# A change to a kernel

A Trainium2 kernel in raw Bass. Each change is traced through the code before it is run; then its result is given, and at the end why.

## The inputs

From the reference program:

~~~python
D_MODEL = 1024
BATCH = 1
SEQ = 1024
DEPTH = 1
DEC_BATCH = 8
DEC_SEQ = 16
PAST_LEN = 256
CHUNK = 64
MIX_WIDTH = D_MODEL
M_HEADS = 4
R_HEADS = 4
M_WIDTH = MIX_WIDTH // 2
R_WIDTH = MIX_WIDTH - M_WIDTH
M_DH = M_WIDTH // M_HEADS
R_DH = R_WIDTH // R_HEADS
IN_WIDTH = 4 * M_WIDTH + 2 * M_HEADS + 4 * R_WIDTH
I_OFF = 4 * M_WIDTH
F_OFF = I_OFF + M_HEADS
ROPE_BASE = 10000.0
PEER_HEADS = 8
PEER_NKEYS = 128
PEER_NEXP = PEER_NKEYS * PEER_NKEYS
PEER_DQ = 256
PEER_TOPK = 16
PEER_BLOCK = 128
LN_EPS = 1e-5
HEAD_EPS = 1e-6
ALPHA = (2.0 * DEPTH) ** 0.25
BETA = (8.0 * DEPTH) ** -0.25
kernel_name = "hymba_mlstm_retention_peer_stream_step"
F32 = jnp.float32
_drawn_inputs = setup_inputs
def setup_inputs(seed: int = 0) -> dict:
    key = jax.random.key(seed)
    ks = jax.random.split(key, 24)
    nrm = lambda k, shp, s: jax.random.normal(k, shp, F32) * s
    D = D_MODEL
    b_in = nrm(ks[10], (DEPTH, IN_WIDTH), 0.02)
    b_in = b_in.at[:, F_OFF:F_OFF + M_HEADS].add(jnp.linspace(3.0, 6.0, M_HEADS))
    w_in = nrm(ks[9], (DEPTH, D, IN_WIDTH), D ** -0.5)
    vcols = jnp.zeros((IN_WIDTH,), F32).at[2 * M_WIDTH:3 * M_WIDTH].set(1.0)
    vcols = vcols.at[F_OFF + M_HEADS + 2 * R_WIDTH:F_OFF + M_HEADS + 3 * R_WIDTH].set(1.0)
    w_in = w_in * (1.0 + (BETA - 1.0) * vcols)
    return {
        "x_prompt": nrm(ks[0], (BATCH, SEQ, D), 1.0),
        "x_sample": nrm(ks[1], (DEC_BATCH, DEC_SEQ, D), 1.0),
        "c_prompt": nrm(ks[2], (BATCH, D), 1.0),
        "c_sample": nrm(ks[3], (DEC_BATCH, D), 1.0),
        "state_mlstm_C": nrm(ks[4], (DEPTH, DEC_BATCH, M_HEADS, M_DH, M_DH), 0.1),
        "state_mlstm_n": nrm(ks[5], (DEPTH, DEC_BATCH, M_HEADS, M_DH), 0.5),
        "state_mlstm_m": nrm(ks[6], (DEPTH, DEC_BATCH, M_HEADS), 0.5),
        "state_ret_S": nrm(ks[7], (DEPTH, DEC_BATCH, R_HEADS, R_DH, R_DH), 0.1),
        "w_ada": nrm(ks[8], (DEPTH, D, 6 * D), D ** -0.5),
        "b_ada": nrm(ks[11], (DEPTH, 6 * D), 0.02),
        "w_in": w_in,
        "b_in": b_in,
        "head_g": 1.0 + nrm(ks[12], (DEPTH, MIX_WIDTH), 0.02),
        "w_out": nrm(ks[13], (DEPTH, MIX_WIDTH, D), BETA * MIX_WIDTH ** -0.5),
        "ln1_g": 1.0 + nrm(ks[14], (DEPTH, D), 0.02),
        "ln1_b": nrm(ks[15], (DEPTH, D), 0.02),
        "w_pq": nrm(ks[16], (DEPTH, D, PEER_HEADS * PEER_DQ), D ** -0.5),
        "sub_keys": nrm(ks[17], (DEPTH, 2, PEER_NKEYS, PEER_DQ // 2), (PEER_DQ // 2) ** -0.5),
        "expert_u": nrm(ks[18], (DEPTH, PEER_NEXP, D), D ** -0.5),
        "expert_v": nrm(ks[19], (DEPTH, PEER_NEXP, D), BETA * PEER_HEADS ** -0.5),
        "ln2_g": 1.0 + nrm(ks[20], (DEPTH, D), 0.02),
        "ln2_b": nrm(ks[21], (DEPTH, D), 0.02),
    }
def setup_inputs(seed=0):
    import zlib
    import numpy as np
    out = dict(_drawn_inputs(seed))
    spreads = {}
    factors = {'head_g': 63.976, 'ln2_g': 24.513, 'ln2_b': 23.392}
    for name, (base, spread) in spreads.items():
        noise = np.random.default_rng([zlib.crc32(name.encode()), seed]).standard_normal(out[name].shape)
        drawn = base * np.exp(spread * noise) if base else spread * noise
        out[name] = __import__('jax').numpy.asarray(drawn.astype(out[name].dtype))
    for name, factor in factors.items():
        out[name] = (out[name] * factor).astype(out[name].dtype)
    return out
~~~

## The kernel

This version passes the check below. Parts that the changes do not touch are left out, as marked.

~~~python
from contextlib import ExitStack
import concourse.bass as bass
from concourse import mybir
F32 = mybir.dt.float32
U32 = mybir.dt.uint32
F32R = mybir.dt.float32r
ALU = mybir.AluOpType
ACT = mybir.ActivationFunctionType
AX = mybir.AxisListType.X
P = 128
D = 1024
KC = D // P
SEQ, SEQS, SLEN = 1024, 8, 16
NP = SEQ // P
NB = NP + 1
SB = NB - 1
# ... lines 17 to 25 left out
ALPHA = 2.0 ** 0.25
# ... lines 27 to 35 left out
HC = 2 * PH
# ... lines 37 to 78 left out
    ds = [np.where(lows.T, np.exp(lg[h] * np.maximum(diff, 0)), 0) for h in range(H)]
# ... lines 80 to 86 left out
class Order:
    def __init__(self, eng):
        self.eng, self.sem = eng, OWN[eng.engine]
        self.restart()
    def link(self, ins):
        self.n += 1
        ins.then_inc(self.sem, 1)
        self.eng.wait_ge(self.sem, self.n)
    def restart(self):
        self.eng.sem_clear(self.sem)
        self.n = 0
def alone(eng):
    eng.sem_inc(TICK[eng.engine], 1)
TICK, OWN = {}, {}
def build(nc, a, o):
    with ExitStack() as top:
        def sem(name):
            return top.enter_context(nc.semaphore(name))
        def dram(name, shape):
            return nc.dram_tensor(name, shape, F32).ap()
        for eng in (nc.scalar, nc.vector, nc.gpsimd):
            TICK[eng.engine] = sem(f"tick_{len(TICK)}")
        for eng in (nc.vector, nc.gpsimd):
            OWN[eng.engine] = sem(f"order_{len(OWN)}")
        mod_d = dram("mod_d", [9, 6 * D])
        x1_d = dram("x1_d", [NTOK, D])
# ... lines 113 to 125 left out
        with ExitStack() as late:
# ... lines 127 to 129 left out
            with nc.sbuf_tensor("h2T", [P, KC, TD + P], F32) as h2T:
# ... lines 131 to 133 left out
            acc = keep("acc", [P, NB, D])
# ... lines 135 to 138 left out
def load_mod_rows(eng, dst, mod_d, part, b, done):
    cols = slice(part * D, (part + 1) * D)
    if b < NP:
        eng.dma_start(dst, mod_d[0, cols].partition_broadcast(P)).then_inc(done, 16 * SEQS)
    else:
        for s in range(SEQS):
            eng.dma_start(dst[s * SLEN:(s + 1) * SLEN, :],
                          mod_d[1 + s, cols].partition_broadcast(SLEN)).then_inc(done, 16)
def modulation_phase(nc, a, sem, mod_d, cst, ones, const):
# ... lines 148 to 151 left out
    with ExitStack() as ctx:
        def sb(name, shape):
            return ctx.enter_context(nc.sbuf_tensor(name, shape, F32))
# ... lines 155 to 160 left out
        cps = ctx.enter_context(nc.psum_tensor("cps", [P, KC, 9], F32))
        mps = ctx.enter_context(nc.psum_tensor("mod_ps", [9, 2, WCOL], F32))
# ... lines 163 to 205 left out
        def _(pe):
            pe.wait_ge(silu_done, 1)
            pe.wait_ge(in_loaded, 64)
            for k in range(KC):
                mm = pe.transpose(cps[:, k, :], c9[:, k * P:(k + 1) * P], ident[0:9, 0:9])
            mm.then_inc(cT_ps, 1)
            pe.wait_ge(cT_done, 1)
            for c in range(NCB):
# ... lines 214 to 216 left out
                for k in range(KC):
                    mm = pe.matmul(mps[:, c % 2, :], cT[:, k, :], wa[:, c % NBUF, k, :],
                                   start=(k == 0), stop=(k == KC - 1))
                mm.then_inc(prod_done, 1)
def mixer_phase(nc, a, o, sem, mod_d, cst, ones, const, hB, gB):
    _, _, C_p, n_p, m_p, S_p, C_s, n_s, m_s, S_s = o
    ident = const("ident")
    with ExitStack() as ctx:
        def sb(name, shape):
            return ctx.enter_context(nc.sbuf_tensor(name, shape, F32))
        def ps(name, shape):
            return ctx.enter_context(nc.psum_tensor(name, shape, F32))
# ... lines 229 to 234 left out
        G = {n: sb("g_" + n, [P, NB, H]) for n in
# ... lines 236 to 245 left out
        with ExitStack() as c2:
            def sb2(name, shape):
                return c2.enter_context(nc.sbuf_tensor(name, shape, F32))
            NX = 4
            xb = sb2("xb", [P, NX, D])
            sh, sc = sb2("sh", [P, D]), sb2("sc", [P, D])
            st, mv, sd, rs = sb2("st", [P, 2, 2, 6]), sb2("mv", [P, 2, 2]), sb2("sd", [P, 2, 1]), sb2("rs", [P, 2, 1])
            x_in = [sem(f"a_x{i}") for i in range(NX)]
            rows_in = sem("a_rows")
            var_ready, sd_ready, h_ready, hT_ps, hT_done = (sem("a_var"), sem("a_sd"), sem("a_h"), sem("a_hTp"),
# ... lines 256 to 266 left out
            def _(sp):
                for b in range(NB):
# ... lines 269 to 274 left out
                    if b == 1:
                        sp.dma_start(wg[:, :, :], a["w_in"][0, :, GATE0:RET0].rearrange("(k p) n -> p k n", p=P)
                                     ).then_inc(g_in, 16)
                        sp.dma_start(bg[:, :], a["b_in"][0, GATE0:RET0].partition_broadcast(P)).then_inc(g_in, 16)
                        for q in range(SEQS):
                            sp.dma_start(G["mp"][q * SLEN:(q + 1) * SLEN, SB, :],
                                         a["state_mlstm_m"][0, q, :].partition_broadcast(SLEN)).then_inc(g_in, 16)
                sp.dma_start(tab[:, :], a["consts"][:, NKEEP:NCONST]).then_inc(rows_in, 16)
                sp.wait_ge(h_ready, NP)
                sp.wait_ge(rows_in, 16 * (2 * SEQS + 1))
                load_mod_rows(sp, sh[:, :], mod_d, 0, SB, rows_in)
                load_mod_rows(sp, sc[:, :], mod_d, 1, SB, rows_in)
                sp.wait_ge(rows_in, 16 * (4 * SEQS + 1))
            @block.scalar
            def _(act):
                for b in range(NB):
                    act.wait_ge(var_ready, b + 1)
                    act.activation(sd[:, b % 2, :], mv[:, b % 2, 1:2], ACT.Sqrt).then_inc(sd_ready, 1)
# ... lines 293 to 296 left out
            def _(dve):
                own = Order(dve)
                def stats(b):
                    dve.wait_ge(x_in[b % NX], 16 * (b // NX + 1))
                    for i in range(2):
                        ins = dve.bn_stats(st[:, b % 2, i, :], xb[:, b % NX, i * 512:(i + 1) * 512])
                    own.link(ins)
                    own.link(dve.bn_aggr(mv[:, b % 2, :], st[:, b % 2, :, :]))
                    dve.tensor_scalar(mv[:, b % 2, 1:2], mv[:, b % 2, 1:2], LN_EPS, None, ALU.add).then_inc(var_ready, 1)
                stats(0)
                for b in range(NB):
# ... lines 308 to 319 stand in the diff
                    pe.wait_ge(hT_done, b + 1)
                    for k in range(KC):
                        mm = pe.matmul(gps[:, b, :], hT[:, k, b * P:(b + 1) * P], wg[:, k, :],
                                       start=(k == 0), stop=(k == KC - 1))
                    return mm
                for b in range(NB):
                    pe.wait_ge(h_ready, b + 1)
                    if b >= 2:
                        pe.wait_ge(hT_done, b - 1)
                    for k in range(KC):
                        mm = pe.transpose(hold[b % 2][k // 4][:, k % 4, :], xb[:, b % NX, k * P:(k + 1) * P], ident)
                    mm.then_inc(hT_ps, 1)
                    if b == 2:
                        pe.wait_ge(g_in, 16 * (2 + SEQS))
                    if b >= 2:
                        gate_product(b - 2)
                for b in range(NB - 2, NB):
                    mm = gate_product(b)
                mm.then_inc(gate_ps, 1)
        with ExitStack() as c2:
# ... lines 340 to 360 left out
            def _(pe):
# ... lines 362 to 373 left out
                pe.matmul(ends[:, SB, :], const("last", P, P), bR[:, SB, :], start=True, stop=True).then_inc(end_ps, 1)
# ... lines 375 to 378 left out
            def _(act):
# ... lines 380 to 382 left out
                act.activation(g["t"], g["t"], ACT.Ln, bias=1.0).then_inc(ln_ready, 1)
# ... lines 384 to 442 left out
        with ExitStack() as c2:
            def sb2(name, shape):
                return c2.enter_context(nc.sbuf_tensor(name, shape, F32))
# ... lines 446 to 461 left out
            w_in_ = [sem(f"c_w{i}") for i in range(2)]
            cs_in = [sem(f"c_cs{i}") for i in range(2)]
            z_done, z_taken, z_ready = sem("c_z"), sem("c_zt"), sem("c_zr")
# ... lines 465 to 481 left out
            def rounds(eng, body):
                for grp in range(2):
                    with eng.Fori(0, H // 2) as i:
                        body(grp, i)
# ... lines 486 to 492 left out
            def _(sp):
                def body(grp, i):
                    for hh in range(2):
                        head = 4 * grp + 2 * i + hh
                        h = 2 * i + hh
                        sp.wait_ge(z_done, NB * (head + 1))
                        sp.wait_ge(z_taken, NB * (head + 1))
                        for dst, src in weights(hh, grp, h):
                            sp.dma_start(dst, src).then_inc(w_in_[hh], 16)
                        sp.wait_ge(state_free[hh], 2 * grp + i + 1)
                        src = a["state_ret_S"] if grp else a["state_mlstm_C"]
                        sp.dma_start(Cs[:, hh, :, 0:DH],
                                     src[0, :, bass.ds(h, 1), :, :].rearrange("b h d e -> d (b h) e")
                                     ).then_inc(cs_in[hh], 16)
                        if not grp:
                            sp.dma_start(Cs[:, hh, :, DH:VW],
                                     a["state_mlstm_n"][0, :, bass.ds(h, 1), :].rearrange("b h d -> d (b h)").unsqueeze(2),
                                     allow_slow_non_contiguous=True).then_inc(cs_in[hh], 16)
# ... lines 511 to 521 left out
                def body(grp, i):
                    for hh in range(2):
                        n = 36 * grp + 18 * i + NB * hh
                        h = 2 * i + hh
                        oc, on, ocs, ons = (S_p, n_p, S_s, n_s) if grp else (C_p, n_p, C_s, n_s)
                        pool.wait_ge(c_ready, n + NP + 1)
                        alone(pool)
                        pool.dma_start(oc[0, 0, bass.ds(h, 1), :, :].rearrange("h d e -> d (h e)"), C[:, hh, 0:DH]
                                       ).then_inc(stored[hh], 16)
                        if not grp:
                            pool.dma_start(n_p[0, 0, bass.ds(h, 1), :].rearrange("h d -> d h"), C[:, hh, DH:VW],
                                           allow_slow_non_contiguous=True).then_inc(stored[hh], 16)
                        pool.wait_ge(c_ready, n + NB + 1)
                        alone(pool)
                        pool.dma_start(ocs[0, :, bass.ds(h, 1), :, :].rearrange("b h d e -> d (b h) e"),
                                       Cs[:, hh, :, 0:DH]).then_inc(stored[hh], 16)
                        if not grp:
                            pool.dma_start(n_s[0, :, bass.ds(h, 1), :].rearrange("b h d -> d (b h)").unsqueeze(2),
                                           Cs[:, hh, :, DH:VW], allow_slow_non_contiguous=True).then_inc(stored[hh], 16)
                        pool.wait_ge(stored[hh], stores_before(grp, i + 1))
                        pool.sem_inc(state_free[hh], 1)
# ... lines 543 to 596 left out
                def body(grp, i):
                    project(grp, i, 0)
                    for j in range(STEPS):
                        if j + 1 < STEPS:
                            project(grp, i, j + 1)
                        small(grp, i, j)
                rounds(pe, body)
            @block.scalar
            def _(act):
                act.wait_ge(zeroed, 3)
                def body(grp, i):
                    for j in range(STEPS):
                        n = 36 * grp + 18 * i + j
                        hh, b, pb = j // NB, j % NB, j % 2
                        head = 4 * grp + 2 * i + hh
                        vw = DH if grp else VW
                        act.wait_ge(qk_done, n + 1)
                        if b == SB:
                            for s in range(SEQS):
                                act.activation(qTs[:, s, s * SLEN:(s + 1) * SLEN], qk_ps[:, 0, s * SLEN:(s + 1) * SLEN],
                                               ACT.Copy)
                        act.activation(qT[:, :, :], qk_ps[:, 0:2, :], ACT.Copy).then_inc(qk_copied, 1)
                        if not grp:
                            act.wait_ge(mrow_done, n + 1)
                            alone(act)
                            act.activation(dm[:, :], m_ps[:, 0, :], ACT.Exp,
                                           bias=G["a"][:, b, bass.ds(2 * i + hh, 1)]).then_inc(dm_ready, 1)
                        act.activation(gB[:, b, bass.ds(head * DH, DH)], zc[:, pb, 2 * DH:3 * DH],
                                       ACT.Copy)
                        act.wait_ge(num_done, n + 1)
                        act.wait_ge(c_ready, n + 1)
                        alone(act)
                        scale = (const("interR", H * (b == SB), H)[:, bass.ds(2 * i + hh, 1)] if grp
                                 else G["inter"][:, b, bass.ds(2 * i + hh, 1)])
                        act.activation(xo[:, 0:vw], xo_ps[:, 0:vw], ACT.Copy, scale=scale).then_inc(inter_ready, 1)
                rounds(act, body)
            @block.vector
            def _(dve):
# ... lines 635 to 703 left out
                def body(grp, i):
                    own.restart()
                    for j in range(STEPS):
                        step(grp, i, j)
                rounds(dve, body)
def output_phase(nc, a, sem, mod_d, x1_d, h2_d, const, hB, gB):
    ident = const("ident")
    NH = 2 * H
    with ExitStack() as ctx:
        def sb(name, shape):
            return ctx.enter_context(nc.sbuf_tensor(name, shape, F32))
        wo = sb("wo", [P, KC, D])
        hg, l1g, l1b = sb("hg", [P, D]), sb("l1g", [P, D]), sb("l1b", [P, D])
        g1, sc2, sh2 = sb("g1", [P, D]), sb("sc2", [P, D]), sb("sh2", [P, D])
        xb = sb("xo_x", [P, 2, D])
        y = sb("y", [P, D])
        eps = sb("eps", [P, 2])
        yT = sb("yT", [P, KC, P])
        x1 = sb("x1", [P, 2, D])
        h2 = sb("h2", [P, 2, D])
        st, mv, sd = sb("st3", [P, NH, 6]), sb("mv3", [P, NH, 2]), sb("sd3", [P, NH])
        st2, mv2, sd2 = sb("st32", [P, 2, 6]), sb("mv32", [P, 2]), sb("sd32", [P, 1])
        tps = [ctx.enter_context(nc.psum_tensor(f"t3{i}", [P, 4, P], F32)) for i in range(2)]
        ops = [ctx.enter_context(nc.psum_tensor(f"o3{i}", [P, D], F32)) for i in range(2)]
        w_in_, rows_in, x_in = sem("d_w"), sem("d_rows"), [sem("d_x0"), sem("d_x1")]
# ... lines 729 to 731 left out
        eps_ready, var_ready, sd_ready = sem("d_eps"), sem("d_var"), sem("d_sd")
        x1_ready, h2_ready = sem("d_x1r"), sem("d_h2")
# ... lines 734 to 753 left out
        def _(pool):
# ... lines 755 to 762 left out
            for b in range(NB):
# ... lines 764 to 766 left out
                pool.wait_ge(h2_ready, b + 1)
                pool.dma_start(x1_d[rows, :], x1[:, b % 2, :]).then_inc(stored[b % 2], 16)
# ... lines 769 to 772 left out
        def _(act):
            def root(n, dst, var, which):
                act.wait_ge(var_ready, n)
                act.activation(dst, var, ACT.Sqrt, bias=eps[:, which:which + 1]).then_inc(sd_ready, 1)
# ... lines 777 to 783 left out
            for b in range(NB):
                act.activation(gB[:, b, MW:D], gB[:, b, MW:D], ACT.Silu).then_inc(sig_ready, 1)
            act.wait_ge(eps_ready, 2)
# ... lines 787 to 801 left out
        def _(pe):
            for b in range(NB):
                pe.wait_ge(y_ready, b + 1)
                for k in range(KC):
                    mm = pe.transpose(tps[k // 4][:, k % 4, :], y[:, k * P:(k + 1) * P], ident)
                mm.then_inc(yT_ps, 1)
                pe.wait_ge(yT_done, b + 1)
                if b == 0:
                    pe.wait_ge(w_in_, 64)
                if b >= 2:
                    pe.wait_ge(x1_ready, b - 1)
                for c in range(2):
                    for k in range(KC):
                        mm = pe.matmul(ops[b % 2][:, c * 512:(c + 1) * 512], yT[:, k, :],
                                       wo[:, k, c * 512:(c + 1) * 512], start=(k == 0), stop=(k == KC - 1))
                mm.then_inc(o_done, 1)
        @block.vector
        def _(dve):
            own = Order(dve)
            asked = [0]
            def ask(ins):
                asked[0] += 1
                ins.then_inc(var_ready, 1)
                return asked[0]
            def stats(src):
                for i in range(2):
# ... lines 828 to 837 stand in the diff
                own.link(ins)
                for h in range(NH):
                    ins = dve.bn_aggr(mv[:, h, :], st[:, h, :])
                return ask(ins)
            def heads(n, b):
                dve.wait_ge(sd_ready, n)
                own.link(dve.reciprocal(sd[:, :], sd[:, :]))
                if b >= 1:
                    dve.wait_ge(yT_ps, b)
                for h in range(NH):
                    cols = slice(h * DH, (h + 1) * DH)
                    ins = dve.tensor_scalar(y[:, cols], hB[:, b, cols], mv[:, h, 0:1], sd[:, h:h + 1],
                                            ALU.subtract, ALU.mult)
# ... lines 851 to 856 left out
            for b in range(NB):
                xv, hv = x1[:, b % 2, :], h2[:, b % 2, :]
                if b >= 2:
                    dve.wait_ge(stored[b % 2], 32 * (b // 2))
                dve.wait_ge(rows_in, 16 * (3 if b < NP else 6) * SEQS)
                dve.wait_ge(o_done, b + 1)
                own.link(dve.tensor_tensor(hv, ops[b % 2][:, :], g1[:, :], ALU.mult))
                dve.wait_ge(x_in[b % 2], 16 * (b // 2 + 1))
                ins = dve.scalar_tensor_tensor(hv, xb[:, b % 2, :], ALPHA, hv, ALU.mult, ALU.add)
                ins.then_inc(x1_ready, 1)
                dve.wait_ge(x1_ready, b + 1)
# ... lines 868 to 882 stand in the diff
    QUADS = P // 4
    with ExitStack() as ctx:
        def sb(name, shape, dt=F32):
            return ctx.enter_context(nc.sbuf_tensor(name, shape, dt))
        wq = sb("wq", [P, KC, HC * P])
        keysT = sb("keysT", [P, 2, P])
        h2 = sb("r_h2", [P, D])
        qT = sb("r_qT", [P, HC, P])
        S, S2 = sb("r_S", [P, HC, NK]), sb("r_S2", [P, HC, NK])
# ... lines 892 to 894 left out
        sv, si, sif = sb("sv", [P, HC, TOPK]), sb("si", [P, HC, TOPK], U32), sb("sif", [P, HC, TOPK])
# ... lines 896 to 905 left out
        qps = [ctx.enter_context(nc.psum_tensor(f"q4{i}", [P, 4, P], F32)) for i in range(2)]
        sps = ctx.enter_context(nc.psum_tensor("s4", [P, HC, NK], F32))
        wps = [ctx.enter_context(nc.psum_tensor(f"w4{i}", [P, 4, NK], F32)) for i in range(2)]
        w_in_, keys_in, kT_ps, kT_done = [sem(f"r_w{i}") for i in range(4)], sem("r_keys"), sem("r_kTp"), sem("r_kT")
        blk_in, h2T_ps, h2T_done, q_ps, q_done, s_ps, s_done, s_free = (
# ... lines 911 to 916 left out
            [sem("r_ws0"), sem("r_ws1")])
        block = ctx.enter_context(nc.Block())
        def rounds(eng, body):
            body(0, 1, True, False)
            with eng.Fori(1, ND) as b:
# ... lines 922 to 929 stand in the diff
        def _(sp):
            sp.dma_start(keys, a["sub_keys"][0].rearrange("c n d -> n c d")).then_inc(keys_in, 16)
            sp.dma_start(h2[:, :], h2_d[0:P, :]).then_inc(blk_in, 16)
            for j in range(4):
                cols = slice(4 * j * P, 4 * (j + 1) * P)
                sp.dma_start(wq[:, :, cols], a["w_pq"][0, :, cols].rearrange("(k p) n -> p k n", p=P)
                             ).then_inc(w_in_[j], 16)
            sp.wait_ge(h2T_ps, 1)
            sp.dma_start(h2[:, :], h2_d[P:2 * P, :]).then_inc(blk_in, 16)
            def body(b, slot, dense, table):
                if not (isinstance(b, int) and b + 2 >= NB):
                    sp.wait_ge(h2T_ps, b + 2)
                    sp.dma_start(h2[:, :], h2_d[bass.ds((b + 2) * P, P), :]).then_inc(blk_in, 16)
                if table:
                    for half in range(2):
                        sp.wait_ge(w_done, QUADS * (b - 1) + QUADS // 2 * (half + 1))
                        sp.dma_start(weight_d[:, :, bass.ds((b - 1) * P + half * HP, HP)].rearrange("i j t -> j i t"),
                                     stage[:, half, :, :]).then_inc(w_stored[half], 16)
            rounds(sp, body)
# ... lines 949 to 951 left out
        def _(pe):
            def front(b, slot, q):
                if q == 0:
                    pe.wait_ge(blk_in, 16 * b + 16)
                if q < 2:
                    for k in range(4):
                        at = (4 * q + k) * P
# ... lines 959 to 974 stand in the diff
                    if g == 0:
                        pe.wait_ge(q_done, 4 * b + 4)
                        pe.wait_ge(s_done, b)
                    for hc in range(4 * g, 4 * g + 4):
                        mm = pe.matmul(sps[:, hc, :], qT[:, hc, :], keysT[:, hc % 2, :], start=True, stop=True)
                    if g == 3:
                        mm.then_inc(s_ps, 1)
            pe.wait_ge(keys_in, 16)
            for c in range(2):
                mm = pe.transpose(qps[0][:, c, :], keys[:, c, :], ident)
# ... lines 985 to 992 stand in the diff
                    if table:
                        n = QUADS * (b - 1) + q
                        pe.wait_ge(hotJ_ready, n + 1)
                        pe.wait_ge(hotJ3_ready, n + 1)
                        pe.wait_ge(hotI_ready, n + 1)
                        if q >= 2:
                            pe.wait_ge(w_done, n - 1)
                        for t in range(4):
                            mm = pe.matmul(wps[q % 2][:, t, :], hotJ[:, q % 2, t, :], hotI[:, q % 2, t, :],
                                           start=True, stop=True)
                        mm.then_inc(w_ps, 1)
                    if slot is not None:
                        front(b + 1, slot, q)
                if dense:
                    pe.wait_ge(pick_ready, b + 1)
                    for c in range(3):
                        mm = pe.transpose(qps[0][:, c, :], pick[:, c, :], ident)
                    mm.then_inc(pickT_ps, 1)
                    pe.wait_ge(pickT_done, b + 1)
                    pe.wait_ge(w_done, QUADS * b)
            rounds(pe, body)
        @block.scalar
        def _(act):
            def front(b, slot, q):
                if q == 1:
                    act.wait_ge(h2T_ps, b + 1)
                    alone(act)
# ... lines 1020 to 1028 stand in the diff
                act.wait_ge(s_ps, b + 1)
                act.wait_ge(s_free, b)
                alone(act)
                for i in range(2):
                    cp = act.activation(S[:, 8 * i:8 * i + 8, :], sps[:, 8 * i:8 * i + 8, :], ACT.Copy)
                cp.then_inc(s_done, 1)
            act.wait_ge(kT_ps, 1)
            act.activation(keysT[:, :, :], qps[0][:, 0:2, :], ACT.Copy).then_inc(kT_done, 1)
# ... lines 1037 to 1039 left out
            def scaled(b, q):
                act.wait_ge(hotI_raw, QUADS * (b - 1) + q + 1)
                for t in range(4 * q, 4 * q + 4):
                    hot = hotI[:, q % 2, t % 4, :]
                    ins = act.activation(hot, hot, ACT.Copy, scale=pickT[:, 2, t:t + 1])
                ins.then_inc(hotI_ready, 1)
            def body(b, slot, dense, table):
                for q in range(QUADS):
                    if q == EXP0:
                        act.wait_ge(tv_ready, b + 1)
                        act.activation(gate, gate, ACT.Exp).then_inc(gexp, 1)
                    if table:
                        for nxt in ((0, 1) if q == 0 else (q + 1,)):
                            if nxt < QUADS:
                                scaled(b, nxt)
                        if q % (QUADS // 2) == 0:
                            act.wait_ge(w_stored[q // (QUADS // 2)], 16 * (b - 1))
                            alone(act)
                        act.wait_ge(w_ps, QUADS * (b - 1) + q + 1)
                        at = 4 * q % HP
                        act.activation(stage[:, 4 * q // HP, :, at:at + 4].rearrange("j i t -> j t i"),
                                       wps[q % 2][:, :, :], ACT.Copy).then_inc(w_done, 1)
                    if slot is not None:
                        front(b + 1, slot, q)
                if slot is not None:
                    scores(b + 1)
                if dense:
                    act.wait_ge(pickT_ps, b + 1)
                    act.activation(pickT[:, :, :], qps[0][:, 0:3, :], ACT.Copy).then_inc(pickT_done, 1)
# ... lines 1069 to 1083 left out
        def _(dve):
# ... lines 1085 to 1104 left out
            def body(b, slot, dense, table):
                own.restart()
                quads = iter(range(QUADS))
                def hot(count):
                    for q in range(QUADS):
                        if not table or count == 0:
                            return
                        q = next(quads, None)
                        if q is None:
                            return
                        count -= 1
                        if q == 0:
                            dve.wait_ge(pickT_done, b)
                        if q >= 2:
                            dve.wait_ge(w_ps, QUADS * (b - 1) + q - 1)
                        dve.tensor_scalar(hotJ[:, q % 2, 3, :], iota, pickT[:, 1, 4 * q + 3:4 * q + 4], None,
                                          ALU.is_equal).then_inc(hotJ3_ready, 1)
                        dve.tensor_tensor(hotI[:, q % 2, :, :], iota.unsqueeze(1).broadcast_to([P, 4, NK]),
                                          pickT[:, 0, 4 * q:4 * q + 4].unsqueeze(2).broadcast_to([P, 4, NK]),
                                          ALU.is_equal).then_inc(hotI_raw, 1)
                selections = [0]
                def between():
# ... lines 1127 to 1133 stand in the diff
                dve.tensor_copy(sif[:, :, :], si[:, :, :])
                v = sv[:, :, :].rearrange("p (h c) k -> p h c k", c=2)
                f = sif[:, :, :].rearrange("p (h c) k -> p h c k", c=2)
                shape = [P, PH, TOPK, TOPK]
                for dst, i0, i1, nj in ((cand[:, :, 0:4 * TOPK], 0, 4, TOPK), (cand[:, :, 4 * TOPK:NC], 4, TOPK, 4)):
                    part_shape = [P, PH, i1 - i0, nj]
                    ins = dve.tensor_tensor(dst.rearrange("p h (i j) -> p h i j", j=nj),
                                            v[:, :, 0, i0:i1].unsqueeze(3).broadcast_to(part_shape),
                                            v[:, :, 1, 0:nj].unsqueeze(2).broadcast_to(part_shape), ALU.add)
                own.link(ins)
                top16(tv, ti, cand, spare, PH, between)
                dve.tensor_tensor(gate, tv[:, :, :], tv[:, :, 0:1].broadcast_to([P, PH, TOPK]),
                                  ALU.subtract).then_inc(tv_ready, 1)
                hot(1)
# ... lines 1148 to 1153 left out
                own.link(dve.scalar_tensor_tensor(i, j, -12.0, i, ALU.add, ALU.max))
                own.link(dve.tensor_scalar(t, i, 4.0, 48.0, ALU.mult, ALU.add))
                own.link(dve.scalar_tensor_tensor(t, i, 16.0, t, ALU.mult, ALU.min))
                own.link(dve.tensor_tensor(j, place, t, ALU.subtract))
# ... lines 1158 to 1174 left out
                dve.sem_inc(s_free, 1)
# ... lines 1176 to 1187 left out
                dve.sem_inc(pick_ready, 1)
            dve.memset(experts[:, NG:NG + 1, :], 0)
            rounds(dve, body)
def expert_phase(nc, a, sem, h2_d, weight_d, const, h2T, h2T_parts, experts, gates, acc):
    ident = const("ident")
    GS = 4
    RS = NK // NG
# ... lines 1195 to 1197 left out
    NU = len(UNITS)
    VB = 4
    HT = TD // 2
    with ExitStack() as ctx:
        def sb(name, shape, dt=F32):
            return ctx.enter_context(nc.sbuf_tensor(name, shape, dt))
# ... lines 1204 to 1214 left out
        tps = ctx.enter_context(nc.psum_tensor("t5", [P, KC, P], F32))
        aps = [ctx.enter_context(nc.psum_tensor(f"a5{i}", [P, HT], F32)) for i in range(2)]
        vps = [ctx.enter_context(nc.psum_tensor(f"v5{i}", [P, 512], F32)) for i in range(VB)]
# ... lines 1218 to 1223 left out
        used = sem("x_used")
        block = ctx.enter_context(nc.Block())
        @block.sync
        def _(sp):
            with sp.Fori(0, NG) as g:
                sp.wait_ge(used, 2 * SLOTS * g)
                sp.dma_start(h2, h2_d[bass.ds(g * P + TD, P), :].rearrange("t (k p) -> t k p", p=P)).then_inc(h2_in, 16)
                for s in range(RS):
                    n, par = RS * g + s, s % 2
# ... lines 1233 to 1257 left out
        def _(pe):
            def products(g, s, lo, hi):
                gp = (s // GS + 1) % 2
                for u in range(lo, hi):
# ... lines 1262 to 1264 left out
                    for q in range(GS):
                        if u == 0:
                            pe.wait_ge(w_ready, 2 * RS * g + 2 * GS * (s // GS) + 2 * q + 2)
                        mm = pe.matmul(vps[(NU * (s // GS) + u) % VB][:, :], w[:, gp, q, t * P:(t + 1) * P],
# ... lines 1269 to 1274 left out
            with pe.Fori(0, NG) as g:
                for s in range(RS):
                    n, par = RS * g + s, s % 2
                    pe.wait_ge(u_in[par], 16 * (RS // 2) * g + 16 * (s // 2 + 1))
                    pe.wait_ge(u_lo, n)
                    for k in range(KC):
                        mm = pe.transpose(tps[:, k, :], ub[:, par, k * P:(k + 1) * P], ident)
# ... lines 1282 to 1286 left out
                    for c in range(2):
                        pe.wait_ge(gelu_done, 2 * n + c + 1)
                        for up, hp in ((0, 0), (0, 1), (1, 0)):
                            if c == 0 and up:
                                pe.wait_ge(u_lo, n + 1)
                            for k in range(KC):
                                mm = pe.matmul(aps[c][:, :], uT[:, up, k, :], hT[hp][:, k, c * HT:(c + 1) * HT],
# ... lines 1294 to 1298 left out
        def _(act):
            act.sem_inc(gelu_done, 2)
            act.activation(hT[0][:, :, :], h2T[:, :, 0:TD], ACT.Copy).then_inc(hi_done, 1)
            with act.Fori(0, NG) as g:
                for s in range(RS):
                    n, par = RS * g + s, s % 2
# ... lines 1305 to 1316 left out
        def _(dve):
            own = Order(dve)
            def take(g, s, u):
                t, h = UNITS[u]
                dve.wait_ge(v_ps, NU * (RS // GS) * g + NU * (s // GS) + u + 1)
                dst = acc[:, t, h * 512:(h + 1) * 512]
                dve.tensor_tensor(dst, vps[(NU * (s // GS) + u) % VB][:, :], dst, ALU.add).then_inc(v_taken, 1)
            def gathered(g, k):
# ... lines 1325 to 1332 left out
                dst = acc[:, bass.ds(g + ND, 1), :]
                src = ring[:, r:r + 1, :]
                if k == SLOTS:
                    dve.tensor_scalar(dst, src, wk, None, ALU.mult).then_inc(used, 1)
                else:
                    dve.wait_ge(used, 2 * SLOTS * g + k + RING)
                    dve.scalar_tensor_tensor(dst, src, wk, dst, ALU.mult, ALU.add).then_inc(used, 1)
# ... lines 1340 to 1345 left out
            dve.memset(acc[:, 0:ND, :], 0.0).then_inc(v_taken, VB)
            dve.sem_inc(uT_ps, 2)
# ... lines 1348 to 1350 left out
            with dve.Fori(0, NG) as g:
                own.restart()
                dve.tensor_copy(ev[:, :].unsqueeze(1), experts[:, bass.ds(g, 1), :]).then_inc(ev_ready, 1)
                dve.wait_ge(h2_in, 16 * g + 16)
                for s in range(RS):
                    n, par = RS * g + s, s % 2
                    if s == RS // 2:
                        dve.wait_ge(used, 2 * SLOTS * g + SLOTS + RING)
                        alone(dve)
                        dve.tensor_copy(eu[:, :].unsqueeze(1), experts[:, bass.ds(g + 1, 1), :]).then_inc(eu_ready, 1)
                        dve.wait_ge(wgelu_done, g + 1)
                        alone(dve)
                        own.link(dve.tensor_tensor(wgt[:, :].unsqueeze(1), wgt[:, :].unsqueeze(1),
                                                   gates[:, bass.ds(g, 1), :], ALU.mult))
                    dve.wait_ge(uT_done, n + 1)
                    dve.tensor_tensor(uT[:, 1, :, :], tps[:, :, :], uT[:, 0, :, :].bitcast(F32), ALU.subtract
# ... lines 1367 to 1372 left out
                    for c in range(2):
                        cols = slice(c * HT, (c + 1) * HT)
                        if c == 0:
                            dve.wait_ge(wt_in[par], 16 * (RS // 2) * g + 16 * (s // 2 + 1))
                        dve.wait_ge(gelu_done, 2 * n + c + 3)
                        dve.tensor_tensor(w[:, s // GS % 2, s % GS, cols], ga[:, cols], wt[:, par, cols], ALU.mult
                                          ).then_inc(w_ready, 1)
            for u in range(NU):
                take(NG, 0, u)
            dve.wait_ge(used, 2 * SLOTS * NG + RING)
# ... lines 1383 to 1475 stand in the diff
_OUTS = [(1, SEQ, D), (SEQS, SLEN, D), (1, 1, H, DH, DH), (1, 1, H, DH), (1, 1, H), (1, 1, H, DH, DH),
         (1, SEQS, H, DH, DH), (1, SEQS, H, DH), (1, SEQS, H), (1, SEQS, H, DH, DH)]
def kernel(**inputs):
    import numpy as np
    import concourse.bacc as bacc
# ... lines 1481 to 1492 left out
~~~

## The check

Each version is built for the chip and then run in the instruction-level simulator with its race detector on. The run must end, and the outputs must be finite and agree with the reference within bounds. A version can fail by a data race, a semaphore race, a deadlock, NaN or inf, wrong values, a read of memory that it has not written, or a refusal by the build. The simulator fills memory that was never written with NaN and refuses most reads of bytes that still belong to an earlier tile.

## Change 1, to the kernel above

~~~diff
--- before.py
+++ after.py
@@ -308,12 +308,11 @@
                     if b + 1 < NB:
                         stats(b + 1)
                     xv = xb[:, b % NX, :]
+                    dve.wait_ge(rows_in, 16 * (2 * SEQS if b < NP else 4 * SEQS + 1))
+                    own.link(dve.scalar_tensor_tensor(xv, xv, mv[:, b % 2, 0:1], sc[:, :], ALU.subtract, ALU.mult))
                     dve.wait_ge(sd_ready, b + 1)
                     own.link(dve.reciprocal(rs[:, b % 2, :], sd[:, b % 2, :]))
-                    own.link(dve.tensor_scalar(xv, xv, mv[:, b % 2, 0:1], rs[:, b % 2, :], ALU.subtract, ALU.mult))
-                    dve.wait_ge(rows_in, 16 * (2 * SEQS if b < NP else 4 * SEQS + 1))
-                    own.link(dve.tensor_tensor(xv, xv, sc[:, :], ALU.mult))
-                    dve.tensor_tensor(xv, xv, sh[:, :], ALU.add).then_inc(h_ready, 1)
+                    dve.scalar_tensor_tensor(xv, xv, rs[:, b % 2, :], sh[:, :], ALU.mult, ALU.add).then_inc(h_ready, 1)
             @block.tensor
             def _(pe):
                 def gate_product(b):
@@ -828,10 +827,11 @@
                     ins = dve.bn_stats(st2[:, i, :], src[:, i * 512:(i + 1) * 512])
                 own.link(ins)
                 return ask(dve.bn_aggr(mv2[:, :], st2[:, :, :]))
-            def normalise(n, dst, src):
+            def normalise(n, dst, src, scale, shift):
+                own.link(dve.scalar_tensor_tensor(dst, src, mv2[:, 0:1], scale[:, :], ALU.subtract, ALU.mult))
                 dve.wait_ge(sd_ready, n)
                 own.link(dve.reciprocal(sd2[:, :], sd2[:, :]))
-                own.link(dve.tensor_scalar(dst, src, mv2[:, 0:1], sd2[:, :], ALU.subtract, ALU.mult))
+                return dve.scalar_tensor_tensor(dst, dst, sd2[:, :], shift[:, :], ALU.mult, ALU.add)
             def heads_stats(b):
                 for h in range(NH):
                     ins = dve.bn_stats(st[:, h, :], hB[:, b, h * DH:(h + 1) * DH])
@@ -868,15 +868,11 @@
                 n1 = stats(hv)
                 if b + 2 < NB:
                     nh = heads_stats(b + 2)
-                normalise(n1, xv, hv)
-                own.link(dve.tensor_tensor(xv, xv, l1g[:, :], ALU.mult))
-                own.link(dve.tensor_tensor(xv, xv, l1b[:, :], ALU.add))
+                own.link(normalise(n1, xv, hv, l1g, l1b))
                 n2 = stats(xv)
                 if b + 2 < NB:
                     heads(nh, b + 2)
-                normalise(n2, hv, xv)
-                own.link(dve.tensor_tensor(hv, hv, sc2[:, :], ALU.mult))
-                dve.tensor_tensor(hv, hv, sh2[:, :], ALU.add).then_inc(h2_ready, 1)
+                normalise(n2, hv, xv, sc2, sh2).then_inc(h2_ready, 1)
                 dve.wait_ge(h2_ready, b + 1)
 def routing_phase(nc, a, sem, h2_d, weight_d, const, h2T, experts, gates):
     ident, iota = const("ident"), const("iota")
@@ -922,8 +918,9 @@
                 body(b, b + 1, True, True)
             for b in range(ND, NB):
                 body(b, ND if b < SB else None, False, b == ND)
-        Q0 = 4
-        S0 = Q0 + HC + 2
+        Q0 = 3
+        QN = 6
+        S0 = Q0 + -(-HC * KC // QN)
         EXP0 = 22
         PACE = 5
         @block.sync
@@ -959,16 +956,17 @@
                         mm = pe.transpose(qps[q][:, k, :], h2[:, at:at + P], ident)
                     if q == 1:
                         mm.then_inc(h2T_ps, 1)
-                hc = q - Q0
-                if 0 <= hc < HC:
-                    if hc == 0:
+                for m in range(max(0, QN * (q - Q0)), min(HC * KC, QN * (q - Q0 + 1))):
+                    hc, k = m // KC, m % KC
+                    if m == 0:
                         pe.wait_ge(h2T_done, b + 1)
-                    if hc >= 8 and hc % 4 == 0:
+                    if hc >= 8 and m % (4 * KC) == 0:
                         pe.wait_ge(q_done, 4 * b + hc // 4 - 1)
-                    for k in range(KC):
-                        mm = pe.matmul(qps[hc // 4 % 2][:, hc % 4, :], wq[:, k, hc * P:(hc + 1) * P],
-                                       h2T[:, k, bass.ds(slot * P, P)], start=(k == 0), stop=(k == KC - 1))
-                    if hc % 4 == 3:
+                    if isinstance(b, int) and b == 0 and m % (4 * KC) == 0:
+                        pe.wait_ge(w_in_[hc // 4], 16)
+                    mm = pe.matmul(qps[hc // 4 % 2][:, hc % 4, :], wq[:, k, hc * P:(hc + 1) * P],
+                                   h2T[:, k, bass.ds(slot * P, P)], start=(k == 0), stop=(k == KC - 1))
+                    if m % (4 * KC) == 4 * KC - 1:
                         mm.then_inc(q_ps, 1)
                 g = q - S0
                 if 0 <= g < 4:
@@ -985,8 +983,6 @@
             mm.then_inc(kT_ps, 1)
             pe.wait_ge(kT_done, 1)
             for q in range(QUADS):
-                if 0 <= q - Q0 < HC and (q - Q0) % 4 == 0:
-                    pe.wait_ge(w_in_[(q - Q0) // 4], 16)
                 front(0, 0, q)
             def body(b, slot, dense, table):
                 for q in range(QUADS):
@@ -1020,9 +1016,9 @@
                     for i in range(2):
                         cp = act.activation(h2T[:, 4 * i:4 * i + 4, bass.ds(slot * P, P)], qps[i][:, :, :], ACT.Copy)
                     cp.then_inc(h2T_done, 1)
-                hc = q - Q0
-                if 0 <= hc < HC and hc % 4 == 3:
-                    j = hc // 4
+                for j in range(4):
+                    if not QN * (q - Q0) < (j + 1) * 4 * KC <= QN * (q - Q0 + 1):
+                        continue
                     act.wait_ge(q_ps, 4 * b + j + 1)
                     act.activation(qT[:, 4 * j:4 * j + 4, :], qps[j % 2][:, :, :], ACT.Copy).then_inc(q_done, 1)
             def scores(b):
@@ -1127,7 +1123,6 @@
                     selections[0] += 1
                     if selections[0] % PACE == 0:
                         hot(1)
-                hot(1)
                 dve.wait_ge(s_done, b + 1)
                 alone(dve)
                 top16(sv, si, S, S2, HC, between)
@@ -1383,93 +1378,72 @@
             dve.wait_ge(v_taken, NU * (NK // GS + 1) + VB)
 def final_phase(nc, a, o, sem, mod_d, x1_d, acc):
     y_p, y_s = o[0], o[1]
+    NZ = 3
     with ExitStack() as ctx:
         def sb(name, shape):
             return ctx.enter_context(nc.sbuf_tensor(name, shape, F32))
         l2g, l2b, eps = sb("l2g", [P, D]), sb("l2b", [P, D]), sb("f_eps", [P, 1])
-        x1, g2, z = sb("f_x1", [P, 2, D]), sb("f_g2", [P, 2, D]), sb("f_z", [P, 2, D])
-        st, mv, sd = sb("f_st", [P, 2, 2, 6]), sb("f_mv", [P, 2, 2]), sb("f_sd", [P, 2])
-        g2_in, rows_in, blk_in = sem("f_g2"), sem("f_rows"), [sem("f_in0"), sem("f_in1")]
-        x_used, var_ready, sd_ready, z_ready, y_stored, eps_ready = (
-            sem("f_used"), sem("f_var"), sem("f_sd"), sem("f_z"), [sem("f_st0"), sem("f_st1")], sem("f_eps"))
+        x1, g2, z = sb("f_x1", [P, NZ, D]), sb("f_g2", [P, 2, D]), sb("f_z", [P, NZ, D])
+        st, mv, sd = sb("f_st", [P, 2, 2, 6]), sb("f_mv", [P, NB, 2]), sb("f_sd", [P, NB])
+        g2_in, rows_in, blk_in = sem("f_g2"), sem("f_rows"), [sem(f"f_in{i}") for i in range(NZ)]
+        x_used, var_ready, sd_ready, z_ready, eps_ready = (
+            sem("f_used"), sem("f_var"), sem("f_sd"), sem("f_z"), sem("f_eps"))
+        y_stored = [sem(f"f_st{i}") for i in range(NZ)]
         block = ctx.enter_context(nc.Block())
-        def rounds(eng, body):
-            with eng.Fori(0, NP // 2) as r:
-                for par in range(2):
-                    body(r * 2 + par, r, par)
-            body(SB, NP // 2, 0)
         @block.sync
         def _(sp):
-            sp.sem_inc(x_used, 2)
+            sp.dma_start(x1[:, 0, :], x1_d[0:P, :]).then_inc(blk_in[0], 16)
             load_mod_rows(sp, g2[:, 0, :], mod_d, 5, 0, g2_in)
-            load_mod_rows(sp, g2[:, 1, :], mod_d, 5, SB, g2_in)
-            def body(b, r, par):
-                sp.wait_ge(x_used, b + 1)
-                sp.dma_start(x1[:, par, :], x1_d[bass.ds(b * P, P), :]).then_inc(blk_in[par], 16)
-            rounds(sp, body)
+            for b in range(1, NB):
+                if b >= NZ:
+                    sp.wait_ge(x_used, b - NZ + 1)
+                sp.dma_start(x1[:, b % NZ, :], x1_d[b * P:(b + 1) * P, :]).then_inc(blk_in[b % NZ], 16)
+                if b == 1:
+                    for dst, src in ((l2g, "ln2_g"), (l2b, "ln2_b")):
+                        sp.dma_start(dst[:, :], a[src][0].partition_broadcast(P)).then_inc(rows_in, 16)
+                    load_mod_rows(sp, g2[:, 1, :], mod_d, 5, SB, g2_in)
         @block.gpsimd
         def _(pool):
-            own = Order(pool)
             pool.memset(eps[:, :], LN_EPS).then_inc(eps_ready, 1)
-            pool.dma_start(l2g[:, :], a["ln2_g"][0].partition_broadcast(P)).then_inc(rows_in, 16)
-            pool.dma_start(l2b[:, :], a["ln2_b"][0].partition_broadcast(P)).then_inc(rows_in, 16)
-            pool.wait_ge(rows_in, 32)
-            def body(b, r, par):
-                own.restart()
+            for b in range(NB):
                 pool.wait_ge(z_ready, b + 1)
-                alone(pool)
-                own.link(pool.tensor_tensor(z[:, par, :], z[:, par, :], l2g[:, :], ALU.mult))
-                own.link(pool.tensor_tensor(z[:, par, :], z[:, par, :], l2b[:, :], ALU.add))
-                if isinstance(b, int):
-                    pool.dma_start(y_s.rearrange("b t d -> (b t) d"), z[:, par, :]).then_inc(y_stored[par], 16)
-                else:
-                    alone(pool)
-                    pool.dma_start(y_p[0, bass.ds(b * P, P), :], z[:, par, :]).then_inc(y_stored[par], 16)
-            rounds(pool, body)
-            pool.wait_ge(y_stored[0], 16 * (NB // 2 + 1))
-            pool.wait_ge(y_stored[1], 16 * (NB // 2))
+                dst = y_p[0, b * P:(b + 1) * P, :] if b < NP else y_s.rearrange("b t d -> (b t) d")
+                pool.dma_start(dst, z[:, b % NZ, :]).then_inc(y_stored[b % NZ], 16)
+            for i in range(NZ):
+                pool.wait_ge(y_stored[i], 16 * len(range(i, NB, NZ)))
         @block.scalar
         def _(act):
             act.wait_ge(eps_ready, 1)
-            def body(b, r, par):
+            for b in range(NB):
                 act.wait_ge(var_ready, b + 1)
-                act.activation(sd[:, par:par + 1], mv[:, par, 1:2], ACT.Sqrt, bias=eps[:, :]).then_inc(sd_ready, 1)
-            rounds(act, body)
+                act.activation(sd[:, b:b + 1], mv[:, b, 1:2], ACT.Sqrt, bias=eps[:, :]).then_inc(sd_ready, 1)
         @block.vector
         def _(dve):
             own = Order(dve)
-            def add(b, r, par, before, which=0):
-                v = z[:, par, :]
-                dve.wait_ge(blk_in[par], 16 * r + 16)
-                if before is not None:
-                    dve.wait_ge(y_stored[par], 16 * before)
-                    alone(dve)
-                own.link(dve.tensor_tensor(z[:, par:par + 1, :], acc[:, bass.ds(b, 1), :],
-                                           g2[:, which:which + 1, :], ALU.mult))
-                own.link(dve.scalar_tensor_tensor(v, x1[:, par, :], ALPHA, v, ALU.mult, ALU.add))
+            def add(b):
+                v = z[:, b % NZ, :]
+                if b >= NZ:
+                    dve.wait_ge(y_stored[b % NZ], 16 * (b // NZ))
+                dve.wait_ge(g2_in, 16 * SEQS * (2 if b == SB else 1))
+                own.link(dve.tensor_tensor(v, acc[:, b, :], g2[:, b // NP, :], ALU.mult))
+                dve.wait_ge(blk_in[b % NZ], 16 * (b // NZ + 1))
+                own.link(dve.scalar_tensor_tensor(v, x1[:, b % NZ, :], ALPHA, v, ALU.mult, ALU.add))
                 dve.sem_inc(x_used, 1)
                 for i in range(2):
-                    ins = dve.bn_stats(st[:, par, i, :], v[:, i * 512:(i + 1) * 512])
+                    ins = dve.bn_stats(st[:, b % 2, i, :], v[:, i * 512:(i + 1) * 512])
                 own.link(ins)
-                dve.bn_aggr(mv[:, par, :], st[:, par, :, :]).then_inc(var_ready, 1)
-            def normalise(b, par):
+                dve.bn_aggr(mv[:, b, :], st[:, b % 2, :, :]).then_inc(var_ready, 1)
+                dve.wait_ge(var_ready, b + 1)
+            add(0)
+            dve.wait_ge(rows_in, 32)
+            for b in range(NB):
+                if b + 1 < NB:
+                    add(b + 1)
+                v = z[:, b % NZ, :]
                 dve.wait_ge(sd_ready, b + 1)
-                alone(dve)
-                v = z[:, par, :]
-                own.link(dve.reciprocal(sd[:, par:par + 1], sd[:, par:par + 1]))
-                dve.tensor_scalar(v, v, mv[:, par, 0:1], sd[:, par:par + 1], ALU.subtract, ALU.mult).then_inc(z_ready, 1)
-            def body(r, which):
-                add(r * 2 + 1, r, 1, r)
-                normalise(r * 2, 0)
-                add(r * 2 + 2, r + 1, 0, r + 1, which)
-                normalise(r * 2 + 1, 1)
-            dve.wait_ge(g2_in, 2 * 16 * SEQS)
-            add(0, 0, 0, None)
-            with dve.Fori(0, NP // 2 - 1) as r:
-                own.restart()
-                body(r, 0)
-            body(NP // 2 - 1, 1)
-            normalise(SB, 0)
+                own.link(dve.scalar_tensor_tensor(v, v, mv[:, b, 0:1], l2g[:, :], ALU.subtract, ALU.mult))
+                own.link(dve.reciprocal(sd[:, b:b + 1], sd[:, b:b + 1]))
+                dve.scalar_tensor_tensor(v, v, sd[:, b:b + 1], l2b[:, :], ALU.mult, ALU.add).then_inc(z_ready, 1)
 _INS = ["x_prompt", "x_sample", "c_prompt", "c_sample", "state_mlstm_C", "state_mlstm_n", "state_mlstm_m",
         "state_ret_S", "w_ada", "b_ada", "w_in", "b_in", "head_g", "w_out", "ln1_g", "ln1_b", "w_pq", "sub_keys",
         "expert_u", "expert_v", "ln2_g", "ln2_b"]
~~~

### Trace

1. The hunks, in order.
 - Mixer layernorm: (x-mean)·sc moves ahead of the sd wait; then ·rs + sh. Touches xb, sc, sh, mv, rs, rows_in, sd_ready, h_ready.
 - `normalise` in output_phase: takes scale and shift and reads mv2 before `wait_ge(sd_ready, n)`.
 - Its two callers use l1g/l1b and sc2/sh2.
 - Routing constants: Q0=3, QN=6, new S0.
 - PE `front`: projections in sixes over qps, and the w_in_ wait moves inside.
 - PE prologue: the w_in_ wait is removed.
 - Act `front`: copies to qT at new q.
 - DVE: the first `hot(1)` is removed.
 - final_phase: NZ=3 slots, unrolled, affine work on DVE, new DMA order, g2_in split.

2. Mixer. Does the first operation read a mean that has landed? `own.link(dve.bn_aggr(mv[:, b % 2, :], ...))` waits before the epsilon add, which only changes column 1. Column 0 is settled. For b=8 the wait is 16*(32+1)=528. SP issues the sample rows after `h_ready >= 8`, given by block 7's last operation, so there is neither a cycle nor an overwrite of sc in use. Act's read of mv column 1 for block b ends before DVE passes `sd_ready, b + 1`, ahead of stats(b+2), which reuses the slot. The operands lie in SBUF, with a [P,1] scalar and one further tensor. Algebra: (x-mean)*sc*rs+sh equals the old result up to rounding.

3. Routing arithmetic. HC=16, KC=8, so 128 matmuls; -(-128//6)=22 and S0=25. Scores fall at q=25..28, inside QUADS=32. Group ends m=31, 63, 95, 127 fall at q=8, 13, 18, 24. Act's test for j=0 at q=8 is 30<32<=36; for j=3 at q=24 it is 126<128<=132. The two sides agree.

4. Can a projection overwrite a qps bank before its copy? At m=64 (q=13) PE waits for q_done 4b+1, which is group 0, copied by Act at q=8. At m=96 (q=19) it waits for 4b+2, which is group 1, copied at q=13. Each hc finishes its eight k before the next start in that bank, and the interleaved table products go to wps. Weight chunks are awaited at m=0, 32, 64, 96 for the literal b=0, before the first reads; later blocks follow on the same queue. This closes.

5. Can the later S0 deadlock? PE at q=25 needs q_done 4b+4, from Act q=24, which sits behind `tv_ready` at EXP0=22. DVE reaches tv_ready from s_done b+1, produced at the end of the previous body. Hots issued before it wait for quad q-2; one fewer hot lowers that demand. In the other direction, Act must see hot index 22 in order to reach q=22 and give gexp. The spacing inside `top16` and the gexp wait are in left-out lines, so the count cannot be completed. `next(quads, None)` tolerates surplus calls. Nothing printed shows a cycle.

6. output_phase. mv2 is produced by `return ask(dve.bn_aggr(mv2[:, :], st2[:, :, :]))`. `ask` only does `ins.then_inc(var_ready, 1)` and returns a number; it does not wait. The old `normalise` first waited for sd_ready n, which Act gives only after var_ready n, so the aggregate was complete. The new one begins with `dve.scalar_tensor_tensor(dst, src, mv2[:, 0:1], scale[:, :], ...)` before that wait. Is anything between them that covers it?

7. Trip b=0, first normalise: `heads_stats(2)` runs between. It issues bn_stats after the aggregate and, by the pattern of `stats`, links it; that helper's tail is printed with `own.link(ins)`. A linked later DVE instruction covers the aggregate. Second normalise: `heads(nh, 2)` links its reciprocal, issued after the second aggregate. The middle trip b=4 is the same, with block 6. Trip b=6 uses block 8, since 8<NB=9.

8. Trip b=7: b+2=9 is not below 9, so both guarded calls are skipped. The DVE stream is bn_stats, bn_stats, the link's wait, bn_aggr writing mv2 with an increment of var_ready, then immediately the scalar_tensor_tensor reading mv2[:,0:1] as its per-partition scalar. There is no wait between them. The same happens at the second normalise, and again twice at b=8. Does queue order suffice? The Trainium skill's Vector engine page says that the drain does not make a same-engine read-after-write safe, and reports a [P,1] statistic used as the next instruction's scalar being read stale. The `Order` class and self-waits such as `dve.wait_ge(x1_ready, b + 1)` exist for this dependency. The later sd_ready wait comes after the read. This is an unordered write and read of SBUF mv2.

9. The new final_phase handles this differently: bn_aggr is followed by `dve.wait_ge(var_ready, b + 1)`, and the read of mv[:, b, 0:1] comes after `dve.wait_ge(sd_ready, b + 1)`, so it is ordered.

10. final_phase slots. x1 block 3 waits for x_used 1, given after the linked read of block 0. z slot 0 for block 3 waits for y_stored[0] 16; block 8 in slot 2 waits for 32. Pool's final counts are 48 each. eps, l2g and l2b are awaited before use. With per-block columns, mv and sd are not reused. Growth is two more 4 KiB slots, in a phase holding roughly 40 KiB beside acc's 36 KiB.

11. g2_in. SP issues the prompt row with increment 128, then at b=1 issues eight sample-row DMAs of 16 on the same semaphore, without waiting for the first. DVE in add(0) waits for 128. Can the sample DMAs supply part of it? Both groups may be in flight. The Trainium skill's DMA page warns that increments of two in-flight DMAs sharing one semaphore can fill a wait early. Here 128 can be met by either mixture, so this is a semaphore race too. The old code waited for all 256.

12. Weighing. Two faults remain. The mv2 read at b=7 is on every schedule, because nothing separates writer and reader, and it stands in output_phase. The g2_in mixture is in final_phase, after routing and experts. The first to be met should be the race on mv2, reported as a data race before any comparison of values. The forecast is a data race.

Verdict before the run: it fails with a data race (chance of passing: 4 in 100).

### Result

The version failed with a data race.

~~~text
RaceCondition: Single-core race (core 0)
READ(mv32) without proper synchronization with prior op WRITE(mv32) which is DVE instruction #1311, but this READ is only synchronized with DVE instructions through #1310.
Prior Instruction I-5473 : DVE BNStatsAggregate wait:S[order_0]>=85 out=[dt.float32@mv32_set:[[2, 128], [1, 2]]] in=[dt.float32@st32_set:[[12, 128], [1, 12]]]  update:S[d_var]++1
Current Instruction I-5474 : DVE TensorScalarPtr out=[dt.float32@x1_set+1024:[[2048, 128], [1, 1024]]] in=[dt.float32@h2_set+1024:[[2048, 128], [1, 1024]], dt.float32@mv32_set:[[2, 128], [1, 1]], dt.float32@l1g_set:[[1024, 128], [1, 1024]]] op0=AluOpType.subtract reverse0=False op1=AluOpType.mult reverse1=False apply_transpose=False is_tensor_scalar_addr=False is_scalar_tensor_tensor=True is_tensor_tensor_scan=False negate_second_output=False  update:S[order_0]++1
~~~

## Trying a fix

Steps 6 and 8 found it: `mv32` is mv2, prior #1311 its aggregate incrementing `d_var`. `x1_set+1024` and `l1g_set` mean slot 1, first normalise, b=7. The early read needs `var_ready` n. Step 11's `g2_in` mixture is mended too, by an SP wait.

~~~diff
--- before.py
+++ after.py
@@ -829,4 +829,5 @@
                 return ask(dve.bn_aggr(mv2[:, :], st2[:, :, :]))
             def normalise(n, dst, src, scale, shift):
+                dve.wait_ge(var_ready, n)
                 own.link(dve.scalar_tensor_tensor(dst, src, mv2[:, 0:1], scale[:, :], ALU.subtract, ALU.mult))
                 dve.wait_ge(sd_ready, n)
@@ -1402,4 +1403,5 @@
                     for dst, src in ((l2g, "ln2_g"), (l2b, "ln2_b")):
                         sp.dma_start(dst[:, :], a[src][0].partition_broadcast(P)).then_inc(rows_in, 16)
+                    sp.wait_ge(g2_in, 16 * SEQS)
                     load_mod_rows(sp, g2[:, 1, :], mod_d, 5, SB, g2_in)
         @block.gpsimd
~~~

`n` is the count returned by `ask`, so the wait covers the mv2 write in both calls of every trip, and its increment is already issued. The SP wait depends only on the prompt row's DMA and orders the sample increments after the counted 128. Neither closes a cycle. The remaining risk is the routing phase, where the spacing of `hot` against `EXP0` rests on left-out lines. Chance of passing: 83 in 100.

The patched version passed the check.

The run confirms that both added waits together satisfy the check; the patched version was not run on a chip. The `var_ready` wait cures the reported fault and keeps the read ahead of `sd_ready`. The SP wait, not run alone, gives up the overlap of the prompt and sample row loads and holds back later `x1` loads. A second semaphore for the sample rows would also do, if one is still free.

## Why change 1 failed

The deciding rule, from the Trainium skill's Vector engine page, is that queue order and the drain do not protect a same-engine read-after-write. Before the change, `wait_ge(sd_ready, n)` protected the read, because ScalarE gives that count only after `var_ready` n. The page measured a stale [P,1] statistic (from `tensor_reduce`) used as the next instruction's scalar, so a chip would likely be harmed too.

The trace in hindsight. The forecast of the change was right, and steps 6 to 8 decided it. Step 5 rested partly on left-out lines of `top16` and the `gexp` wait; the patched version keeps the routing lines and passes, which settles that doubt for the check. The second fault of step 11 was not shown by a run, since the first error came before it.

To carry over. When a read is moved ahead of a semaphore wait that ordered it after its writer, find what else orders it there, also where one engine both writes and reads. Check the trips that skip guarded work which separates the two elsewhere.
